# A change to a kernel

A Trainium2 kernel in Tile. Each change is traced through the code before it is run; then its result is given, and at the end why.

## The reference

~~~python
import numpy as np
def setup_inputs():
    m, k, n = 4096, 4096, 4096
    return {
        "a": np.random.randn(m, k).astype(np.float32),
        "b": np.random.randn(k, n).astype(np.float32),
        "bias": np.random.randn(n).astype(np.float32),
    }
def reference(a: np.ndarray, b: np.ndarray, bias: np.ndarray) -> np.ndarray:
    return np.tanh(np.matmul(a, b) + bias)
import numpy as _np_drawn
_drawn = setup_inputs
def setup_inputs():
    _np_drawn.random.seed(43460892)
    return _drawn()
~~~

## The kernel

This version passes the check below. Parts that the changes do not touch are left out, as marked.

~~~python
import heapq
from bisect import bisect_left, insort
from contextlib import ExitStack
import concourse.bass as bass
import concourse.tile as tile
from concourse import mybir
from concourse._compat import with_exitstack
from concourse.bass import ds
P = 128
QP = 32
NB = 512
NH = NB // 2
NCW = 2 * NB
T = 16
TB = 4
TP = T // 2
G = 2
WARM = 11
fp32 = mybir.dt.float32
fp16 = mybir.dt.float16
ADD = mybir.AluOpType.add
SUB = mybir.AluOpType.subtract
TANH = mybir.ActivationFunctionType.Tanh
PLACES = 51
UNITS = {"big": 4, "out": 2, "half": 1}
TWO = 1
KEPT = ((), ("s1", "a22", "s4"), ("a11", "a12", "s3", "s2", "s1", "a22", "s4"), ())
# ... lines 28 to 38 stand in the diff
    (0, 1, 2, 2, 2, 2, 2, 2),
    (0, 3, 3, 3, 3, 3, 3, 3),
)
BASIS = ("a11", "a12", "a22", "s2")
STORED = BASIS + ("s1", "s3", "s4")
Q_ORDER = (0, 2, 1, 3)
class Buf:
    def __init__(self, name, shape, dtype=fp16, cls="big", atoms=1):
        self.name, self.shape, self.dtype, self.cls = name, shape, dtype, cls
        self.atoms = range(atoms)
        self.writer, self.readers = {}, {}
        self.users = 0
        self.place = self.tile = None
        self.due = None
    def __getitem__(self, key):
        return self.tile[key]
class Place:
    def __init__(self, whole, at, units, over=None):
        self.whole, self.at, self.units, self.over = whole, at, units, over
        self.box = over.box if over and over.units < 4 else {}
        self.mate = None
class Places:
# ... lines 61 to 72 left out
    def give(self, place):
# ... lines 74 to 77 left out
        else:
            line.append(place)
class Bank:
    def __init__(self, index):
        self.index = index
        self.atoms = range(2)
        self.writer, self.readers = {}, {}
        self.pe, self.rest = None, set()
        self.make = self.tile = None
    def __getitem__(self, key):
        if self.tile is None:
            self.tile = self.make(self.index)
# ... lines 90 to 96 stand in the diff
    LATE = 0.1
    FAR = 50.0
    def __init__(self):
        self.ops = []
        self.bufs = []
        self.last_pe = None
    def buf(self, *args, **kw):
        buf = Buf(*args, **kw)
        self.bufs.append(buf)
        return buf
    def add(self, eng, dur, emit, reads=(), writes=(), nbytes=0, hw=True, soft=None, early=0.0, lead=0.0, reach=1e9, after=None, rate=None):
# ... lines 108 to 113 stand in the diff
        for group, writing in ((reads, False), (writes, True)):
            for access in group:
                buf, atoms = access if isinstance(access, tuple) else (access, access.atoms)
                if isinstance(buf, Bank):
                    if eng == "PE":
                        preds |= buf.rest
                        buf.rest = set()
                        buf.pe = op
                        buf.writer, buf.readers = {}, {}
                        continue
                    if buf.pe:
                        preds.add(buf.pe)
# ... lines 126 to 139 left out
        op.bufs = [b for b in seen if b.cls]
# ... lines 141 to 146 left out
        op.preds = preds
        op.succs = []
# ... lines 149 to 154 left out
    def rank(self):
# ... lines 156 to 159 left out
        for op in self.ops:
            if op.soft is not None:
                after = max((p.due + p.dur + self.lag_between(p, op) for p in op.preds), default=op.due)
# ... lines 163 to 166 left out
    def schedule(self):
# ... lines 168 to 170 left out
        for i, b in enumerate(self.bufs):
            if b.users:
                b.order = (b.due, i)
                insort(queue[b.cls], b.order)
        ready = {e: [] for e in ("PE", "DVE", "ACT", "POOL", "SP")}
        busy = dict.fromkeys(ready, 0.0)
        pipes = ([], [])
        clock = [0.0, 0]
        events = [(0.0, -1, 0)]
        for op in self.ops:
            op.left = len(op.preds)
            op.ready = 0.0
# ... lines 183 to 188 stand in the diff
            near = (at_pe[0] + (op.early or 1e9), 0)
            for b in want:
                until = min(b.order, near)
                e4, e2, e1 = (bisect_left(queue[cls], until) for cls in UNITS)
                w, h, q = places.room()
                same = sum(x.cls == b.cls for x in want) - 1
                q2 = max(0, (e1 - q + 1) // 2)
                if b.cls == "big":
                    e2 = min(e2, max(0, SMALL - small[0]))
                    ok = w > max(same, e4 + max(0, (e2 + q2 - h + 1) // 2))
                elif b.cls == "out":
# ... lines 200 to 224 left out
        while events:
            now = events[0][0]
            while events and events[0][0] <= now + 1e-9:
                _, n, kind = heapq.heappop(events)
# ... lines 229 to 231 left out
                elif kind == 4:
                    op = self.ops[n]
                    flow(now)
                    pipes[op.hw].append([op.lag - 2.0, op])
                    next_flow(now)
                elif kind == 1:
                    op = self.ops[n]
                    done += 1
                    for b in op.bufs:
                        b.users -= 1
                        if not b.users:
# ... lines 243 to 248 stand in the diff
                                heapq.heappush(events, (now, s.n, 2))
                elif kind == 2:
                    op = self.ops[n]
                    insort(ready[op.eng], (op.due, op.n))
            for eng, waiting in ready.items():
                if busy[eng] > now + 1e-9:
# ... lines 255 to 260 stand in the diff
                    for b in op.bufs:
                        if b.place is None:
                            b.place = places.take(UNITS[b.cls])
                            small[0] += b.cls == "out"
                            queue[b.cls].remove(b.order)
                    op.start = now
                    if eng == "PE":
                        at_pe[0] = op.due
                    end = now + op.dur
# ... lines 270 to 275 stand in the diff
                    heapq.heappush(events, (op.done, n, 1))
                    for s in op.succs:
                        s.ready = max(s.ready, end if s.eng == eng else op.done)
                        s.left -= 1
                        if not s.left:
                            heapq.heappush(events, (s.ready, s.n, 2))
                    break
        assert done == len(self.ops), (done, len(self.ops))
        return sorted(self.ops, key=lambda op: (op.start, op.n))
# ... lines 285 to 292 left out
):
    nc = tc.nc
    M, K = a.shape
# ... lines 296 to 298 left out
    NP = M // (2 * P)
    KQ = K // 4
    singles = ctx.enter_context(tc.tile_pool(name="singles", bufs=1))
    places = ctx.enter_context(tc.tile_pool(name="places", bufs=1))
    psum = ctx.enter_context(tc.tile_pool(name="psum", bufs=1, space=bass.MemoryType.PSUM))
    dram = ctx.enter_context(tc.tile_pool(name="dram", bufs=1, space=bass.MemoryType.DRAM))
    ctx.enter_context(tc.manual_schedule())
    plan = Plan()
    add, new = plan.add, plan.buf
    def fixed(name, shape, dtype):
        buf = Buf(name, shape, dtype, cls=None)
        buf.tile = singles.tile(shape, dtype, name=name)
        return buf
    def bank_tile(i):
        return psum.tile([P, NB], fp32, name=f"ps_{i}", tag=f"ps_{i}")
# ... lines 314 to 329 stand in the diff
        buf.tile = dram.tile([P, 2, NB], fp32, name=f"state_{i}")
        states.append(buf)
    zeros = fixed("zeros", [P, NB], fp16)
    ident = fixed("ident", [P, P], fp16)
    LO, HI = ds(0, NH), ds(NH, NH)
    HALF = (LO, HI)
    def dve(n, emit, reads, writes, wide=False, **kw):
        add("DVE", 0.15 + n / (960 if wide else 1900), emit, reads, writes, **kw)
    def act(n, emit, reads, writes, **kw):
        add("ACT", 0.17 + n / 1200, emit, reads, writes, **kw)
    def tt(o, x, y, op, n, reads, writes, wide=True, **kw):
        dve(n, lambda: nc.vector.tensor_tensor(out=o(), in0=x(), in1=y(), op=op), reads, writes, wide, **kw)
    def copy(o, x, n, reads, writes, **kw):
        act(n, lambda: nc.scalar.copy(o(), x()), reads, writes, **kw)
    def at(buf, *key):
        key = key if len(key) > 1 else key[0] if key else slice(None)
        return lambda: buf[key]
    ALL = slice(None)
# ... lines 348 to 358 left out
    def transpose(dst, src, h=1, t0=0):
# ... lines 360 to 370 left out
    def load_rows(tl, srcs, nbytes, rate=325e3):
        def emit():
            for q in Q_ORDER:
                src, key = srcs(q)
                nc.gpsimd.dma_start(out=tl[(ds(q * QP, QP), *key)], in_=src)
        add("POOL", 4 * 0.55, emit, (), (tl,), nbytes=nbytes, hw=False, rate=rate)
    def natural(pair, kept, own=False):
        s = {}
        for name in ("a11", "a22", "a21", "a12"):
            r, h = int(name[1]) - 1, int(name[2]) - 1
            tl = new("nat", [P, 4, T * QP])
            s[name] = new(name, [P, T, P], atoms=2)
            def srcs(q, r=r, h=h):
                src = a[ds((2 * pair + r) * P, P), ds(q * KQ + h * T * QP, T * QP)]
                return src.rearrange("(mb p) k -> p mb k", p=QP), ()
            load_rows(tl, srcs, P * T * P * 4)
            for u in range(2):
                def emit(dst=s[name], tl=tl, u=u, h=h):
                    transpose(dst[ALL, ALL, ds(u * 2 * QP, 2 * QP)], tl[ALL, ds(2 * u, 2), ALL], h)
                add("DVE", turn_time(1024, h), emit, (tl,), ((s[name], (u,)),))
        if own:
            asum(s, "s3", "a11", "a21", SUB)
        asum(s, "s1", "a21", "a22", ADD)
        asum(s, "s2", "s1", "a11", SUB)
        if not own:
            asum(s, "s3", "a11", "a21", SUB, over="a21")
# ... lines 397 to 424 stand in the diff
        s[name] = s[over] if over else new(name, [P, T, P], atoms=2)
        tt(at(s[name]), at(x), at(y), op, T * P, (x, y), (s[name],), wide=False)
# ... lines 427 to 444 stand in the diff
        if isinstance(pq[0][name], Skew):
            x, y = pq[0][name].x, pq[0][name].y
            v = new("v" + name, [P, TP, P], cls="out")
            z = new("z" + name, [P, T, P], atoms=2)
# ... lines 449 to 459 stand in the diff
        for o, i, x, k, w, l, op in (
            (y, 0, q, lo, q, hi, ADD), (y, 1, y, lo, p, lo, SUB),
            (z, 0, p, lo, q, lo, SUB), (z, 1, p, hi, y, hi, SUB),
        ):
            tt(
                at(o, ALL, (lo, hi)[i]), at(x, ALL, k), at(w, ALL, l), op, TP * P,
                [(v, (0,) if v is y and k is lo and v is x else (1,)) if v is y else v for v in (x, w)],
                ((o, (i,)),), wide=False,
# ... lines 468 to 477 stand in the diff
        }
    class Block:
        def __init__(self, bufs, j=None):
            self.bufs, self.j = bufs, j
            self.n = TB // len(bufs)
        def part(self, i, of, half=None):
            nt = TB // of
            buf, t0 = self.bufs[i * nt // self.n], i * nt % self.n
            cols = ALL if half is None else (LO, HI)[half]
            js = (0, 1) if half is None else (half,)
            if self.j is None:
                return buf, (ALL, ds(t0, nt), cols), [2 * t + h for t in range(t0, t0 + nt) for h in js]
# ... lines 490 to 492 left out
        def parts(self, half=None):
            return [self.part(i, len(self.bufs), half) for i in range(len(self.bufs))]
        def deps(self, half=None):
            return [(buf, atoms) for buf, _, atoms in self.parts(half)]
        def tile(self, t, half=None):
            buf, key, _ = self.part(t, TB, half)
            return buf[key][:, 0]
    def block(name):
        return Block([new(name, [P, TB, NB], atoms=2 * TB)])
    def load_b(buf, c, k0, nt, j=None, t0=0, early=0.0):
        dx, dt = (1, QP) if k0 >= TB else (TB, 1)
        n, first = (2 * NB, c * NCW) if j is None else (NB, c * NCW + j * NB)
        k1 = k0 - k0 % TB
        off = b.offset + (k1 * QP + (k0 - k1) * dt) * N + first
        one = nt == 1
# ... lines 508 to 514 stand in the diff
                dst = buf[ds(q * QP, QP)]
# ... lines 516 to 522 stand in the diff
        bop[name, blk] = block(name)
        load_b(bop[name, blk].bufs[0], c, (int(name[1]) - 1) * T + blk * TB, TB, int(name[2]) - 1, early=early)
    def subtract(o, x, y, half=(None,) * 3, early=0.0):
        of = max(len(v.bufs) for v in (o, x, y))
        for i in range(of):
            (ob, ok, oa), (xb, xk, xa), (yb, yk, ya) = (v.part(i, of, h) for v, h in zip((o, x, y), half))
            n = TB // of * (NB if half[0] is None else NH)
            tt(
                at(ob, *ok), at(xb, *xk), at(yb, *yk), SUB, n,
                ((xb, xa), (yb, ya)), ((ob, oa),), wide=False, early=early,
            )
    def bsum(bop, name, blk, early=0.0):
        x, y = {"t1": ("b12", "b11"), "t2": ("b22", "t1"), "t3": ("b22", "b12"), "t4": ("b21", "t2")}[name]
        x, y = bop[x, blk], bop[y, blk]
        bop[name, blk] = bop["b12", blk] if name == "t3" else block(name)
        subtract(bop[name, blk], x, y, early=early)
    def bsums(bop, blk, early=0.0):
        for name in ("t1", "t2", "t3", "t4"):
            bsum(bop, name, blk, early)
    class Quarter:
        def __init__(self, block=None, half=0, buf=None, i=0):
            self.block, self.half, self.buf, self.i = block, half, buf, i
            self.bufs = block.bufs if block else [buf]
        def part(self, i, of, _=None):
# ... lines 547 to 550 left out
        def deps(self):
            return self.block.deps(self.half) if self.block else [(self.buf, (self.i,))]
        def tile(self, t):
            return self.block.tile(t, self.half) if self.block else self.buf[ALL, self.i * TB + t, ALL]
    def fine_right(bop, name, keep_raw=False, early=0.0):
        fine = {}
        tiles = [new(f"{k}{name}", [P, TP, NH], atoms=2) for k in ("f1", "f2", "f4", "f3")[:3 + keep_raw]]
        for i in range(2):
            (q11, q12), (q21, q22) = ([Quarter(bop[name, r + i], h) for h in range(2)] for r in (0, 2))
            f1, f2, f4 = (Quarter(buf=tl, i=i) for tl in tiles[:3])
            f3 = Quarter(buf=tiles[3], i=i) if keep_raw else q12
            for o, x, y in ((f1, q12, q11), (f2, q22, f1), (f3, q22, q12), (f4, q21, f2)):
                subtract(o, x, y, (0, 0, 0), early)
            for p, v in {"p1": q11, "p2": q21, "p3": q22, "p7": f3, "p5": f1, "p6": f2, "p4": f4}.items():
                fine[p, i] = v
        return fine
    def product(bank, left, right, t0, nt, start=False):
        for k in range(t0, t0 + nt, TB):
            rb = right[k // TB]
            def emit(k=k, rb=rb):
                for t in range(TB):
                    nc.tensor.matmul(
                        bank[ALL], left[ALL, k + t, ALL], rb.tile(t),
                        start=start and k == t0 and t == 0, stop=k + t == t0 + nt - 1,
                        skip_group_check=True,
                    )
            add("PE", TB * 0.2158, emit, ((left, left.atoms), *rb.deps()), (bank,))
    def fine_product(bank, half, left, right, p):
        buf, at_ = left[p]
        for i in range(2):
            rb = right[p, i]
            def emit(i=i, rb=rb):
                for t in range(TB):
                    nc.tensor.matmul(
                        bank[ALL, HALF[half]], buf[ALL, at_ * TP + i * TB + t, ALL], rb.tile(t),
                        start=False, stop=i == 1 and t == TB - 1, skip_group_check=True,
                    )
# ... lines 588 to 600 left out
        to = {}
# ... lines 602 to 615 left out
        o, w, buf, atom = place("d")
# ... lines 617 to 623 left out
        oy, wy, _, _ = place("y")
        tt(oy, at(be, ALL, LO), at(u), ADD, NH, ((be, (0,)), u), (wy,))
        oz, wz, _, _ = place("z")
        tt(oz, at(al, ALL, HI), at(s), ADD, NH, ((al, (1,)), s), (wz,))
        oo, wo, _, _ = place("o")
# ... lines 629 to 639 left out
    def load_bias(c):
        k = {}
        k["b1"] = new("bias", [P, 2, NB], fp32, atoms=2)
        src = bias[ds(c * NCW, NCW)]
        add(
            "SP", 0.34,
            lambda: nc.sync.dma_start(
                out=k["b1"][ALL].rearrange("P a b -> P (a b)"),
                in_=bass.AP(tensor=src.tensor, offset=src.offset, ap=[[0, P], *src.ap]),
            ),
            (), (k["b1"],), nbytes=P * NCW * 4,
        )
        return k
    def finish_bias(k):
        b1 = k["b1"]
        tt(at(b1, ALL, 1), at(b1, ALL, 1), at(b1, ALL, 0), SUB, NB, ((b1, (0, 1)),), ((b1, (1,)),))
        k["e"] = e = new("edge", [P, 2, NB], fp32, atoms=2)
        for i in range(2):
            tt(at(e, ALL, i, LO), at(b1, ALL, i, HI), at(b1, ALL, i, LO), SUB, NH, ((b1, (i,)),), ((e, (i,)),))
            dve(NH, lambda i=i: nc.vector.memset(e[ALL, i, HI], 0.0), (), ((e, (i,)),))
# ... lines 660 to 665 left out
    def work(duo, name, s, part=None, last=True):
        d, c, k, bop, pair = duo, duo.c, duo.k, duo.bop, duo.pairs[s]
        left, right, bank = {
            "P1": ("a11", "b11", D), "P2": ("a12", "b21", D), "P7": ("s3", "t3", I), "P6": ("s2", "t2", Z),
            "P5": ("s1", "t1", C), "P3": ("s4", "b22", C), "P4": ("a22", "t4", Z),
        }[name]
        bank = bank[s]
# ... lines 673 to 678 left out
        t0, nt = (0, T) if part is None or name == "P3" else (part * TP, TP)
        start = name == "P1" or (name == "P7" and part != 1)
        product(bank, a_[left], [bop.get((right, i)) for i in range(4)], t0, nt, start)
        b1 = k["b1"]
# ... lines 683 to 752 left out
    def run_duo(d, before):
        d.p7, d.p5, d.u, d.wait = [None] * 2, [None] * 2, [None] * 2, [False] * 2
# ... lines 755 to 797 left out
        d.p5 = [None] * 2
        d.p5 = fine(d.a, d.bop, d.right["P5"], "P5", "s1", edge(d.k, 1), lambda: p6_early(d, 0))
        finish_p6(d, 0)
        work(d, "P2", 0)
        d.p7 = fine(d.a, d.bop, d.right["P7"], "P7", "s3", None, lambda: work(d, "P6", 1))
# ... lines 803 to 809 left out
    class Fine:
        def __init__(self, pq, name, right, duo, kept, const=None):
            self.left, self.right = fine_left(pq, name, duo, kept), right
            self.al, self.be = self.here = next_banks()
            self.pre, self.edge, self.deps = const or (at(zeros, ALL, LO), None, (zeros,))
        def run(self, bank, half, p):
            fine_product(bank, half, self.left, self.right, p)
        def first(self):
            al, be = self.al, self.be
            copy(at(be, ALL, LO), self.pre, NH, self.deps, ((be, (0,)),))
            self.run(be, 0, "p1")
            copy(at(al, ALL, LO), at(be, ALL, LO), NH, ((be, (0,)),), ((al, (0,)),))
        def second(self):
            al, be = self.al, self.be
            self.u = new("u", [P, NH], fp32, "half")
            self.run(al, 0, "p2")
            self.run(be, 0, "p6")
            if self.edge:
                tt(at(al, ALL, HI), at(be, ALL, LO), self.edge, ADD, NH, ((be, (0,)), *self.deps), ((al, (1,)),))
            else:
                copy(at(al, ALL, HI), at(be, ALL, LO), NH, ((be, (0,)),), ((al, (1,)),))
            copy(at(self.u), at(be, ALL, LO), NH, ((be, (0,)),), (self.u,))
        def third(self):
            al, be, u = self.al, self.be, self.u
            self.run(be, 0, "p7")
            tt(at(u), at(be, ALL, LO), at(u), SUB, NH, ((be, (0,)), u), (u,))
            self.run(al, 1, "p5")
            tt(at(be, ALL, HI), at(al, ALL, HI), at(u), ADD, NH, ((al, (1,)), u), ((be, (1,)),))
        def fourth(self):
            self.run(self.be, 0, "p4")
            self.run(self.al, 1, "p3")
    class Plain:
        def __init__(self, pq, name, right, pre=None, here=None):
            self.left, self.right, self.pre = [s[name] for s in pq], right, pre
            self.fresh = not pre and not here
            self.here = here or next_banks()
        def run(self, s, part):
            bank = self.here[s]
            if self.pre and not part:
                src, dep = self.pre(s)
                copy(at(bank), src, NB, dep, (bank,))
            product(bank, self.left[s], self.right, part * TP, TP, self.fresh and not part)
        def first(self):
            self.run(0, 0)
        def second(self):
            self.run(0, 1)
        def third(self):
            self.run(1, 0)
        def fourth(self):
            self.run(1, 1)
    ring, kept_banks = [0, 1, 2, 3], []
    def next_banks():
        i = next(i for i in ring if i not in kept_banks)
        ring.remove(i)
        ring.append(i)
        return banks[2 * i], banks[2 * i + 1]
    def finish_in(tl, s, row, col):
        act(NB, lambda: nc.scalar.activation(tl[ALL, s], tl[ALL, s], TANH), ((tl, (s,)),), ((tl, (s,)),), soft=2.0)
        add(
            "SP", 0.34,
            lambda: nc.sync.dma_start(out=out[ds(row * P, P), ds(col, NB)], in_=tl[ALL, s]),
            ((tl, (s,)),), (), nbytes=P * NB * 4, soft=1.0,
        )
# ... lines 873 to 889 stand in the diff
            tl = new("nat", [P, 2, 2 * T * QP])
            def srcs(q, u=u):
                src = a[ds((2 * pair + r) * P + u * 2 * QP, 2 * QP), ds(q * KQ, KQ)]
                return src.rearrange("(mb p) k -> p mb k", p=QP), ()
            load_rows(tl, srcs, P * T * P * 4, 362e3)
            for h, dst in enumerate(pq):
                def emit(dst=dst, tl=tl, u=u, h=h):
                    transpose(dst[ALL, ALL, ds(u * 2 * QP, 2 * QP)], tl[ALL, ALL, ds(h * T * QP, T * QP)], h)
                add("DVE", turn_time(1024, h), emit, (tl,), ((dst, (u,)),), soft=SOFT)
    def fetch_fine(pq, name, pairs, fine):
        duo = min(pairs) // 2
        if fine and (name, duo) in skewed:
            pq[0][name] = pq[1][name] = Skew(name, duo)
            return
        for s, p in zip(pq, pairs):
            s.update(fetch((name,), p))
    def uppers(c, i, pairs):
        if not set(pairs) <= stored:
            return [upper(p) for p in pairs]
        pq = [{}, {}]
        fetch_fine(pq, "a11", pairs, True)
        fetch_fine(pq, "a12", pairs, i < SECONDS[c])
        return pq
    def lowers(c, pairs, fine):
        if not set(pairs) <= whole:
# ... lines 915 to 920 stand in the diff
        if pair in stored:
            return fetch(("a11", "a12"), pair)
        s = {}
        natural_rows(pair, 0, s)
        keep(pair, s, ("a11", "a12"))
        return s
    def others(c, pair, fine):
        if pair in whole:
            return fetch(("s3", "s2", "s1", "a22", "s4"), pair)
        if pair in stored:
            s = fetch(("a22", "s2", "a11", "a12"), pair)
# ... lines 932 to 942 left out
        if c < NC - 1 and (pair in SUMS or c > 1):
            spare = [name for p, name in (("P7", "s3"), ("P5", "s1"), ("P3", "s4")) if p in fine and name in KEPT[c]]
# ... lines 945 to 948 left out
    def step(one, after):
        one.first()
        if waiting:
            waiting.pop()(one.second)
        else:
            one.second()
        def rest(between):
            one.third()
            between()
            one.fourth()
            for s, bank in enumerate(one.here):
# ... lines 960 to 971 stand in the diff
                    Fine(pq, "a12", rights["P2"], min(pairs) // 2, "a12" in KEPT[c]),
                    lambda s, bank: finish_two(bank, st, s, 2 * pairs[s], c * NCW),
                )
                return
            kept_banks.remove(here[0].index // 2)
            ring.remove(here[0].index // 2)
            ring.append(here[0].index // 2)
            one = Plain(pq, "a12", [bop["b21", i] for i in range(4)], here=here)
            step(one, lambda s, bank: finish(bank, 2 * pairs[s], c * NCW))
        for i, pairs in enumerate(duos):
            pq = held if i == 0 and held else uppers(c, i, pairs)
            duo = min(pairs) // 2
            one = Fine(pq, "a11", rights["P1"], duo, "a11" in KEPT[c], ramp(k, 0))
# ... lines 985 to 1003 stand in the diff
            return lambda s: (at(tl, ALL, s), ((tl, (s,)),))
        for i, pairs in enumerate(duos):
            duo = min(pairs) // 2
            if i:
                st = new("st", [P, 2, NB], fp32, atoms=2)
                add(
                    "SP", 0.34,
                    lambda st=st, duo=duo: nc.sync.dma_start(out=st[ALL], in_=states[duo][ALL]),
                    (states[duo],), (st,), nbytes=P * NCW * 4, reach=REACH,
                )
            p7 = new("p7", [P, 2, NB], fp32, atoms=2)
            cs = new("cs", [P, 2, NB], fp32, atoms=2)
            fine = ("P6", "P7", "P5", "P4", "P3")[5 - RISE[c][i]:]
            pq = lowers(c, pairs, fine)
            def make(name, pq, src, right, const=None, start=None, fine=fine, duo=duo):
                if name in fine:
                    return Fine(pq, src, rights[name], duo, src in KEPT[c], const)
                return Plain(pq, src, [bop[right, i] for i in range(4)], start)
            def after_seven(s, bank, p7=p7):
                copy(at(p7, ALL, s), at(bank), NB, (bank,), ((p7, (s,)),))
            def after_six(s, bank, st=st, fine=fine):
# ... lines 1025 to 1033 left out
            def after_four(s, bank, st=st, pairs=pairs, fine=fine):
                if "P4" in fine:
                    finish_sum(bank, st, s, 2 * pairs[s] + 1, c * NCW)
                else:
                    finish(bank, 2 * pairs[s] + 1, c * NCW)
            def after_three(s, bank, cs=cs, pairs=pairs, fine=fine):
                if "P3" in fine:
                    finish_sum(bank, cs, s, 2 * pairs[s], c * NCW + NB)
                else:
                    finish(bank, 2 * pairs[s], c * NCW + NB)
            for p in ("P7", "P6", "P5", "P4", "P3"):
                if p in fine and p not in rights:
# ... lines 1046 to 1052 stand in the diff
    bop, aq, spill = {}, {}, {}
    nobank = {}
    rows4 = [(m, j) for m in range(4) for j in range(2)]
    swapped = [(m, j) for m in (1, 0, 3, 2) for j in range(2)]
    H1 = (2, 0, 1, 3)
    g0, g1 = range(4), range(4, 8)
    def mb(m, j):
        return banks[2 * (m % 4) + j]
    for m in range(8):
        for h in range(2):
            aq[m, h] = new(f"o{m}{h}", [P, T, P], atoms=4)
# ... lines 1064 to 1070 left out
    first = new("first", [P, 4, 4, TB * QP], atoms=4)
    for m in g0:
        src = a[ds(m * P, P), :].rearrange("p (q k) -> p q k", q=4)[:, :, ds(0, TB * QP)]
# ... lines 1074 to 1077 left out
    add(
        "POOL", 0.5,
        lambda: nc.gpsimd.affine_select(
            out=ident[ALL], in_=ident[ALL], compare_op=mybir.AluOpType.is_equal, fill=0.0,
            base=0, pattern=[[-1, P]], channel_multiplier=1,
        ),
        (ident,), (ident,), lead=5.0,
    )
    def both_columns(h, blk):
        bufs = [new(f"b{h + 1}", [P, 2, 2, NB], atoms=TB * 2) for _ in range(2)]
# ... lines 1088 to 1102 stand in the diff
        def srcs(q):
            src = a[ds(m * P, nrow * P), ds(q * KQ + h * T * QP + t0 * QP, nk * QP)]
            return src.rearrange("(mb p) k -> p mb k", p=QP), ()
        load_rows(tl, srcs, nrow * P * nk * P * 4, {TB: 194e3, TP: 265e3, T: 325e3}[nk])
        for r in range(nrow):
            def emit(r=r):
                transpose(aq[m + r, h][ALL, ds(t0, nk), ALL], tl[ALL, ds(4 * r, 4), ALL], h, t0)
            add(
                "DVE", turn_time(P * nk, h, t0), emit, (tl,),
                ((aq[m + r, h], range(t0 // TB, (t0 + nk) // TB)),),
# ... lines 1113 to 1125 left out
    def mms(todo):
        reads, writes, steps = {}, [], []
        for m, j, kt, start, stop in todo:
# ... lines 1129 to 1132 left out
            buf, _, atoms = rb.part(tb, TB)
# ... lines 1134 to 1136 left out
        def emit():
            for bank, left, t, rb, tb, start, stop in steps:
                nc.tensor.matmul(
                    bank[ALL], left[ALL, t, ALL], rb.tile(tb),
                    start=start, stop=stop, skip_group_check=True,
                )
# ... lines 1143 to 1153 left out
        copy(at(spill[m], ALL, j), at(mb(m, j)), NB, (mb(m, j),), ((spill[m], (j,)),), soft=1.0)
    def take_up(m, j, k=None):
        bank, src = mb(m, j), spill[m]
# ... lines 1157 to 1164 left out
        box = {}
        def emit():
            box["tp"] = tp = psum.tile([P, TB, P], fp16, name="tp", tag=f"ps_{4 + m}")
            for t in range(TB):
                nc.tensor.transpose(tp[:, t, :], first[ALL, m].rearrange("P q (x t) -> P t (q x)", t=TB)[:, t], ident[ALL])
# ... lines 1170 to 1190 left out
        down(m, j, 2, TB, stop=True)
# ... lines 1192 to 1213 left out
    for blk in H1[:3]:
# ... lines 1215 to 1223 left out
    for blk in range(4):
        bsums(bop, blk)
    early = {4, 5, 6, 7, 8, 9, 10, 11, 12, 13, 14, 15}
    stored |= early if TWO == 1 else set(range(NP))
    k, before, held = k0, None, None
    for c in range(NC):
        duos = [[2 * i, 2 * i + 1] for i in ORDER[c]]
        if c >= TWO:
            k = load_bias(c)
            finish_bias(k)
            bop, rights = {}, {}
            for name in ("b11", "b21"):
                for blk in range(4):
                    raw_b(bop, c, name, blk, NEAR)
            rights["P1"] = fine_right(bop, "b11", True, NEAR)
            if SECONDS[c]:
# ... lines 1240 to 1262 stand in the diff
            d.c, d.k, d.bop, d.pairs = c, k, bop, sorted(pairs)
# ... lines 1264 to 1282 stand in the diff
                        fines[name] = fine_right(bop, r)
            d.right = fines
            before = run_duo(d, before)
            held = d.a
    waiting.pop()(lambda: None)
    def place_tile(buf):
        place = buf.place
        if place.units == 4:
            return places.tile(buf.shape, buf.dtype, name=buf.name, tag=f"big{place.whole}")
        if not place.box:
            n = 2 * NB if place.whole < PLACES else NB
            place.box["tile"] = places.tile([P, n], fp32, name="parts", tag=f"big{place.whole}")
        tl = place.box["tile"][ALL, ds(place.at * NH, place.units * NH)]
        return tl.bitcast(fp16).rearrange("p (t m) -> p t m", m=P) if buf.dtype == fp16 else tl
    for op in plan.schedule():
        for buf in op.bufs:
# ... lines 1299 to 1303 left out
def kernel(**inputs):
# ... lines 1305 to 1311 left out
    for name in _INS:
# ... lines 1313 to 1316 left out
        args.append(nc.dram_tensor(f"in_{name}_dram", a.shape, _mybir.dt.from_np(a.dtype), kind="ExternalInput").ap())
    for i, (shape, dtype) in enumerate(_OUTS):
        dt = _mybir.dt.from_np(_np.dtype(dtype))
        args.append(nc.dram_tensor(f"out_{i}_dram", shape, dt, kind="ExternalOutput").ap())
# ... lines 1321 to 1325 left out
~~~

## The check

Each version is built for the chip and then run in the instruction-level simulator with its race detector on. The run must end, and the outputs must be finite and agree with the reference within bounds. A version can fail by a data race, a semaphore race, a deadlock, NaN or inf, wrong values, a read of memory that it has not written, or a refusal by the build. The simulator fills memory that was never written with NaN and refuses most reads of bytes that still belong to an earlier tile. Tile gives a tile its slot at its first write; tiles of one tag take their slots in the order in which the code first writes them, while other ready work may be reordered; a deadlock over slots is found when the kernel is built.

## Change 1, to the kernel above

~~~diff
--- before.py
+++ after.py
@@ -28,11 +28,15 @@
 NEAR = 12.0
 REACH = 20.0
 ORDER = ((2, 3, 4, 5, 6, 7), (7, 6, 5, 0, 4, 1, 3, 2), (2, 0, 1, 3, 4, 5, 6, 7), (7, 6, 5, 4, 3, 2, 1, 0))
-SUMS = tuple(range(14))
+SUMS = tuple(range(16))
 SOFT = 1.5
 BEHIND = 2
+THREE = (False, False, True, True)
+LATER = 6
+PLAIN = (0, 0, 0, 0)
 SMALL = 5
-RISE = ((), (3, 3, 3, 3, 3, 3, 3, 3), (4, 4, 5, 5, 5, 5, 4, 4), (4, 4, 5, 5, 5, 5, 5, 5))
+RING = (16, 8)
+RISE = ((), (3, 3, 3, 3, 3, 3, 3, 3), (3, 4, 4, 4, 4, 4, 4, 4), (3, 4, 4, 4, 4, 4, 4, 4))
 SECONDS = (0, 4, 5, 8)
 STEEP = (
     (0, 1, 1, 1, 1, 1),
@@ -90,7 +94,7 @@
         return self.tile[key]
 class Op:
     __slots__ = (
-        "n", "eng", "dur", "lag", "emit", "preds", "succs", "bufs", "nbytes", "hw", "soft", "early", "lead", "reach",
+        "parts", "n", "eng", "dur", "lag", "emit", "preds", "succs", "bufs", "nbytes", "hw", "soft", "early", "lead", "reach",
         "due", "left", "start", "done", "ready",
     )
 class Plan:
@@ -108,6 +112,7 @@
         op = Op()
         op.n, op.eng, op.dur, op.emit = len(self.ops), eng, dur, emit
         op.nbytes, op.hw, op.soft, op.early, op.lead = nbytes, hw, soft, early, lead
+        op.parts = 4 if dur > 1 and not hw else 1
         op.reach = reach
         op.lag = 2.0 + nbytes / (rate or (375e3 if hw else 325e3)) if nbytes else self.LATE
         preds, seen = set(), {}
@@ -183,6 +188,7 @@
             if not op.left:
                 insort(ready[op.eng], (op.due, op.n))
         done, small = 0, [0]
+        under_way = dict.fromkeys(ready, 0)
         at_pe = [min(op.due for op in self.ops if op.eng == "PE")]
         def fits(op):
             want = [b for b in op.bufs if b.place is None]
@@ -243,6 +249,7 @@
                             places.give(b.place)
                             small[0] -= b.cls == "out"
                     if op.nbytes:
+                        under_way[op.eng] -= op.parts
                         for s in op.succs:
                             s.left -= 1
                             if not s.left:
@@ -255,6 +262,8 @@
                     continue
                 for i, (_, n) in enumerate(waiting):
                     op = self.ops[n]
+                    if op.nbytes and under_way[eng] + op.parts > RING[op.hw]:
+                        break
                     if not fits(op):
                         continue
                     waiting.pop(i)
@@ -270,6 +279,7 @@
                     busy[eng] = end
                     heapq.heappush(events, (end, -1, 0))
                     if op.nbytes:
+                        under_way[eng] += op.parts
                         heapq.heappush(events, (end, n, 4))
                         break
                     op.done = end + op.lag
@@ -314,16 +324,11 @@
     banks = [Bank(i) for i in range(8)]
     for bank in banks:
         bank.make = bank_tile
-    scratch = []
-    for i in range(NP):
-        buf = Buf(f"scratch_{i}", None, cls=None, atoms=len(STORED))
-        buf.tile = dram.tile([P, len(STORED), T, P], fp16, name=f"scratch_{i}")
-        scratch.append(buf)
-    skews = {}
+    scratch = {}
     for i in range(NP // 2):
         for name in STORED:
-            buf = skews[name, i] = Buf(f"skew_{name}_{i}", None, cls=None)
-            buf.tile = dram.tile([P, TP, P], fp16, name=f"skew_{name}_{i}")
+            buf = scratch[name, i] = Buf(f"{name}_{i}", None, cls=None, atoms=5)
+            buf.tile = dram.tile([P, 5, TP, P], fp16, name=f"{name}_{i}")
     states = []
     for i in range(NP // 2):
         buf = Buf(f"state_{i}", None, cls=None)
@@ -397,28 +402,32 @@
         if kept:
             keep(pair, s)
         return s
+    def move(name, duo, first, tl, t0, n, out, **kw):
+        box = scratch[name, duo]
+        dram_, key = (box, range(first, first + n)), (ALL, ds(t0 * TP, n * TP))
+        sb = tl if out else (tl, range(t0, t0 + n))
+        def emit():
+            far, near = box[ALL, ds(first, n)], tl[key].rearrange("p (n t) m -> p n t m", n=n)
+            nc.sync.dma_start(out=far if out else near, in_=near if out else far)
+        add("SP", 0.34, emit, (sb if out else dram_,), (dram_ if out else sb,), nbytes=P * n * TP * P * 2, **kw)
     def keep(pair, s, names=BASIS, spare=()):
         for name in names:
-            i = STORED.index(name)
-            t = ds(TP, TP) if name in spare else ALL
-            add(
-                "SP", 0.34,
-                lambda i=i, src=s[name], t=t: nc.sync.dma_start(out=scratch[pair][ALL, i, t, ALL], in_=src[ALL, t]),
-                (s[name],), ((scratch[pair], (i,)),), nbytes=P * (TP if name in spare else T) * P * 2,
-                soft=3.0 if names is BASIS else 12.0,
-            )
-    def fetched(pair):
+            soft = 3.0 if names is BASIS else 12.0
+            if pair % 2 == 0:
+                move(name, pair // 2, 1, s[name], 0, 2, True, soft=soft)
+                continue
+            move(name, pair // 2, 3, s[name], 1, 1, True, soft=soft)
+            if name not in spare:
+                move(name, pair // 2, 4, s[name], 0, 1, True, soft=soft)
+    def fetch(names, pair):
         s = {}
-        for name in ("a11", "s2", "a22", "a12"):
-            i = BASIS.index(name)
+        for name in names:
             s[name] = new(name, [P, T, P], atoms=2)
-            add(
-                "SP", 0.34,
-                lambda i=i, dst=s[name]: nc.sync.dma_start(out=dst[ALL], in_=scratch[pair][ALL, i, ALL, ALL]),
-                ((scratch[pair], (i,)),), (s[name],), nbytes=P * T * P * 2,
-            )
-        asum(s, "s1", "s2", "a11", ADD)
-        asum(s, "s3", "a22", "s2", SUB)
+            if pair % 2 == 0:
+                move(name, pair // 2, 1, s[name], 0, 2, False, reach=REACH)
+            else:
+                move(name, pair // 2, 4, s[name], 0, 1, False, reach=REACH)
+                move(name, pair // 2, 3, s[name], 1, 1, False, reach=REACH)
         return s
     def asum(s, name, x, y, op, over=None):
         x, y = s[x], s[y]
@@ -427,18 +436,8 @@
     class Skew:
         def __init__(self, name, duo):
             self.x, self.y = (new(k + name, [P, T, P], atoms=2) for k in "xy")
-            i = STORED.index(name)
-            for tl, half, src, deps in (
-                (self.y, 1, scratch[2 * duo][ALL, i, ds(0, TP)], (scratch[2 * duo], (i,))),
-                (self.y, 0, skews[name, duo][ALL], skews[name, duo]),
-                (self.x, 0, scratch[2 * duo + 1][ALL, i, ds(TP, TP)], (scratch[2 * duo + 1], (i,))),
-                (self.x, 1, scratch[2 * duo][ALL, i, ds(TP, TP)], (scratch[2 * duo], (i,))),
-            ):
-                add(
-                    "SP", 0.34,
-                    lambda tl=tl, half=half, src=src: nc.sync.dma_start(out=tl[ALL, ds(half * TP, TP)], in_=src),
-                    (deps,), ((tl, (half,)),), nbytes=P * TP * P * 2, reach=REACH,
-                )
+            move(name, duo, 0, self.y, 0, 2, False, reach=REACH)
+            move(name, duo, 2, self.x, 0, 2, False, reach=REACH)
     skewed = set()
     def fine_left(pq, name, duo=None, kept=False):
         lo, hi = ds(0, TP), ds(TP, TP)
@@ -449,11 +448,11 @@
             tt(at(v), at(y, ALL, lo), at(y, ALL, hi), ADD, TP * P, (y,), (v,), wide=False)
             for i in range(2):
                 tt(
-                    at(z, ALL, (lo, hi)[i]), at(x, ALL, (lo, hi)[i]), at(y, ALL, lo), SUB, TP * P,
-                    ((x, (i,)), (y, (0,))), ((z, (i,)),), wide=False,
+                    at(z, ALL, (lo, hi)[i]), at(x, ALL, (hi, lo)[i]), at(y, ALL, lo), SUB, TP * P,
+                    ((x, (1 - i,)), (y, (0,))), ((z, (i,)),), wide=False,
                 )
             return {
-                "p1": (y, 1), "p5": (v, 0), "p7": (z, 0), "p6": (y, 0), "p2": (x, 1), "p4": (x, 0), "p3": (z, 1),
+                "p1": (y, 1), "p5": (v, 0), "p7": (z, 0), "p6": (y, 0), "p2": (x, 0), "p4": (x, 1), "p3": (z, 1),
             }
         p, q = (s[name] for s in pq)
         y, z = new("y" + name, [P, T, P], atoms=2), new("z" + name, [P, T, P], atoms=2)
@@ -468,10 +467,7 @@
             )
         if kept and (name, duo) not in skewed:
             skewed.add((name, duo))
-            add(
-                "SP", 0.34, lambda: nc.sync.dma_start(out=skews[name, duo][ALL], in_=y[ALL, hi]),
-                ((y, (1,)),), (skews[name, duo],), nbytes=P * TP * P * 2, soft=12.0,
-            )
+            move(name, duo, 0, y, 1, 1, True, soft=12.0)
         return {
             "p1": (p, 0), "p5": (y, 0), "p7": (z, 0), "p6": (y, 1),
             "p2": (p, 1), "p4": (q, 1), "p3": (z, 1),
@@ -508,7 +504,7 @@
         def emit():
             if one:
                 src = bass.AP(tensor=b.tensor, offset=off, ap=[[KQ * N, 4], [dx * N, QP], [1, n]])
-                nc.gpsimd.dma_start(out=buf[ALL, t0].rearrange("p j n -> p (j n)"), in_=src)
+                nc.gpsimd.dma_start(out=buf[ALL, t0], in_=src)
                 return
             for q in Q_ORDER:
                 src = bass.AP(tensor=b.tensor, offset=off + q * KQ * N, ap=[[dx * N, QP], [dt * N, nt], [1, n]])
@@ -516,7 +512,7 @@
                 nc.gpsimd.dma_start(out=dst.rearrange("p t j n -> p t (j n)") if j is None else dst, in_=src)
         add(
             "POOL", 0.55 * (1 if one else 4), emit, (),
-            ((buf, range(4 * t0, 4 * t0 + 4)) if one else buf,),
+            ((buf, (2 * t0, 2 * t0 + 1)) if one else buf,),
             nbytes=nt * P * n * 4, hw=False, early=early, rate=325e3 if j is not None else 362e3,
         )
     def raw_b(bop, c, name, blk, early=0.0):
@@ -873,17 +869,6 @@
     def finish_sum(bank, part, s, row, col):
         tt(at(part, ALL, s), at(bank), at(part, ALL, s), ADD, NB, (bank, (part, (s,))), ((part, (s,)),), soft=3.0)
         finish_in(part, s, row, col)
-    def fetch(names, pair):
-        s = {}
-        for name in names:
-            i = STORED.index(name)
-            s[name] = new(name, [P, T, P], atoms=2)
-            add(
-                "SP", 0.34,
-                lambda i=i, dst=s[name]: nc.sync.dma_start(out=dst[ALL], in_=scratch[pair][ALL, i, ALL, ALL]),
-                ((scratch[pair], (i,)),), (s[name],), nbytes=P * T * P * 2, reach=REACH,
-            )
-        return s
     def natural_rows(pair, r, s):
         pq = [s.setdefault(f"a{r + 1}{h + 1}", new(f"a{r + 1}{h + 1}", [P, T, P], atoms=2)) for h in range(2)]
         for u in range(2):
@@ -915,6 +900,8 @@
             return [others(c, p, fine) for p in pairs]
         pq = [{}, {}]
         for product, name in (("P7", "s3"), ("P6", "s2"), ("P5", "s1"), ("P4", "a22"), ("P3", "s4")):
+            if product == "P6" and THREE[c]:
+                continue
             fetch_fine(pq, name, pairs, product in fine)
         return pq
     def upper(pair):
@@ -960,12 +947,33 @@
                 after(s, bank)
         waiting.append(rest)
     def pass_one(c, k, bop, rights, duos, held):
-        later = []
+        later, last = [], []
         def finish_two(bank, st, s, row, col):
             o = new("o", [P, NB], fp32, "out")
             tt(at(o), at(bank), at(st, ALL, s), ADD, NB, (bank, (st, (s,))), (o,), soft=3.0)
             act(NB, lambda: nc.scalar.activation(o[ALL], o[ALL], TANH), (o,), (o,), soft=2.0)
             store(o, row, col, NB)
+        def six(i, pq, st, pairs, here):
+            duo = min(pairs) // 2
+            fine = i >= PLAIN[c]
+            fetch_fine(pq, "s2", pairs, fine)
+            def after(s, bank):
+                if fine:
+                    tt(at(st, ALL, s), at(bank), at(st, ALL, s), ADD, NB, (bank, (st, (s,))), ((st, (s,)),))
+                else:
+                    copy(at(st, ALL, s), at(bank), NB, (bank,), ((st, (s,)),))
+                if s and i < len(duos) - 1:
+                    put(st, duo)
+            if fine:
+                one = Fine(pq, "s2", rights["P6"], duo, "s2" in KEPT[c])
+            else:
+                one = Plain(pq, "s2", [bop["t2", i] for i in range(4)], lambda s: (at(st, ALL, s), ((st, (s,)),)))
+            step(one, after)
+        def put(st, duo):
+            add(
+                "SP", 0.34, lambda: nc.sync.dma_start(out=states[duo][ALL], in_=st[ALL]),
+                (st,), (states[duo],), nbytes=P * NCW * 4, soft=3.0,
+            )
         def two(i, pq, st, pairs, here):
             if i < SECONDS[c]:
                 step(
@@ -985,19 +993,21 @@
             st = new("st", [P, 2, NB], fp32, atoms=2)
             def after_one(s, bank, st=st, duo=duo, i=i):
                 copy(at(st, ALL, s), at(bank), NB, (bank,), ((st, (s,)),))
-                if s and i < len(duos) - 1:
-                    add(
-                        "SP", 0.34, lambda: nc.sync.dma_start(out=states[duo][ALL], in_=st[ALL]),
-                        (st,), (states[duo],), nbytes=P * NCW * 4, soft=3.0,
-                    )
+                if s and i < len(duos) - 1 and not THREE[c]:
+                    put(st, duo)
             step(one, after_one)
             later.append((i, pq, st, pairs, one.here))
             if i >= SECONDS[c]:
                 kept_banks.append(one.here[0].index // 2)
             if len(later) > BEHIND:
-                two(*later.pop(0))
+                two(*later[0])
+                last.append(later.pop(0))
+            if THREE[c] and len(last) > LATER:
+                six(*last.pop(0))
         for x in later:
             two(*x)
+        for x in last + later if THREE[c] else ():
+            six(*x)
         return st
     def pass_two(c, k, bop, rights, duos, st):
         def pre(tl):
@@ -1046,7 +1056,8 @@
                     name = {"P7": "t3", "P6": "t2", "P5": "t1", "P4": "t4", "P3": "b22"}[p]
                     rights[p] = fine_right(bop, name, p == "P6" and RISE[c][-1] < 5, NEAR)
             step(make("P7", pq, "s3", "t3"), after_seven)
-            step(make("P6", pq, "s2", "t2", start=pre(st)), after_six)
+            if not THREE[c]:
+                step(make("P6", pq, "s2", "t2", start=pre(st)), after_six)
             step(make("P5", pq, "s1", "t1", ramp(k, 1), lambda s: (at(k["b1"], ALL, s), ((k["b1"], (s,)),))), after_five)
             step(make("P4", pq, "a22", "t4", start=pre(st)), after_four)
             step(make("P3", pq, "s4", "b22", start=pre(cs)), after_three)
@@ -1088,15 +1099,17 @@
         for j in range(2):
             bop[f"b{h + 1}{j + 1}", blk] = Block(bufs, j)
         for i, buf in enumerate(bufs):
-            k = h * T + blk * TB + 2 * i
-            if h or blk:
-                load_b(buf, 0, k, 2)
-            else:
-                for t in range(2):
-                    load_b(buf, 0, k + t, 1, t0=t)
-    for h in range(2):
-        for blk in H1 if h else range(4):
-            both_columns(h, blk)
+            load_b(buf, 0, h * T + blk * TB + 2 * i, 2)
+    for name in ("b11", "b12"):
+        bop[name, 0] = block(name)
+    for t in range(TB):
+        for j in range(2):
+            load_b(bop[f"b1{j + 1}", 0].bufs[0], 0, t, 1, j, t)
+    for blk in range(1, 4):
+        raw_b(bop, 0, "b11", blk)
+        raw_b(bop, 0, "b12", blk)
+    for blk in H1:
+        both_columns(1, blk)
     def land(m, k0, nk, nrow):
         h, t0 = divmod(k0, T)
         tl = new("land", [P, 4 * nrow, nk * QP])
@@ -1240,23 +1253,20 @@
                 rights["P2"] = fine_right(bop, "b21", True, NEAR)
             if before:
                 waiting.append(lambda between, before=before: (before(), between()))
+            def rest():
+                for blk in range(4):
+                    for name in ("b12", "b22"):
+                        raw_b(bop, c, name, blk, NEAR)
+                    bsums(bop, blk, NEAR)
+            if THREE[c]:
+                rest()
+                rights["P6"] = fine_right(bop, "t2", True, NEAR)
             st = pass_one(c, k, bop, rights, duos, held)
-            for blk in range(4):
-                for name in ("b12", "b22"):
-                    raw_b(bop, c, name, blk, NEAR)
-                bsums(bop, blk, NEAR)
+            if not THREE[c]:
+                rest()
             pass_two(c, k, bop, rights, duos[::-1], st)
             before = held = None
             continue
-        if c:
-            k = load_bias(c)
-            finish_bias(k)
-            bop = {}
-            for part in range(2):
-                for blk in (2 * part, 2 * part + 1):
-                    for name in ("b11", "b12", "b22", "b21"):
-                        raw_b(bop, c, name, blk)
-                    bsums(bop, blk)
         fines = {}
         for i, pairs in enumerate(duos):
             d = Duo()
@@ -1264,19 +1274,7 @@
             d.parts = c > 0 and i == 0
             d.last = d.stays = i == len(duos) - 1 and c < TWO - 1
             d.x = STEEP[c][i]
-            if d.parts:
-                d.a = held
-            elif c == 0 or (c == 1 and not set(pairs) <= early):
-                d.a = [
-                    natural(p, c == 1 or p in early, c == 0 and i == 0) if c == 0 or p not in early else fetched(p)
-                    for p in d.pairs
-                ]
-            else:
-                d.a = [fetched(p) for p in d.pairs]
-            if c == 1 and not d.parts:
-                for p, s in zip(d.pairs, d.a):
-                    if p in SUMS:
-                        keep(p, s, ("s1", "s3"))
+            d.a = [natural(p, p in early, i == 0) for p in d.pairs]
             if d.x and not d.parts:
                 for name, r in (("P1", "b11"), ("P7", "t3"), ("P5", "t1"))[:d.x]:
                     if name not in fines:
~~~

### Trace

1. The hunks, in order.
- Constants: `SUMS` grows to 16 pairs; `THREE`, `LATER = 6`, `PLAIN`, `RING = (16, 8)` are new; `RISE[2]`, `RISE[3]` become (3, 4, ..., 4).
- `Op`, `add`, `schedule`: `op.parts` and `under_way` cap DMAs in flight per engine in the plan.
- `scratch[name, duo]`: one DRAM tile `[P, 5, TP, P]`, 5 atoms, replaces `scratch` and `skews`.
- `move`, `keep`, `fetch` on these slots; `fetched` and the old `fetch` go.
- `Skew`: two loads instead of four; `fine_left` swaps the halves of `x`; the skew store goes to slot 0.
- `load_b`: destination and atoms of the `one` case.
- `lowers` skips `s2` when `THREE[c]`.
- `pass_one` gains `six` and `put`; `pass_two` drops P6 when `THREE[c]`.
- First `b11`, `b12` blocks become plain `block`s.
- Main loop: `rest()` and `rights["P6"]` come before `pass_one` for c = 2, 3; the non-`TWO` loop shrinks.

2. Can the ring stall the plan? `RING[False] = 16`, `RING[True] = 8`. `load_rows` has dur 2.2 and `hw=False`, so 4 parts; SP DMAs have 1. Each increment is undone at the kind 1 event under `if op.nbytes`. The new `break` skips every later op of that engine. If `under_way > 0`, a completion is pending and reopens the engine. If it is 0, `0 + 4 > 16` is false and the loop behaves as before. The emit order and the places that buffers take can change; data order still comes from `preds`.

3. Slot map. Even pair: `move(name, duo, 1, s[name], 0, 2, True)` writes slots 1, 2 with t 0:8 and 8:16. Odd pair: slot 3 gets t 8:16 (`t0 = 1`), slot 4 gets t 0:8 unless spare. Slot 0 gets `y[hi]`. `fetch` mirrors this: slots 1, 2 for even; 4 into half 0 and 3 into half 1 for odd. `box[ALL, ds(first, n)]` is `[P, n, 8, 128]` and `tl[key]` rearranged with `n=n` has the same shape, both fp16, so SP needs no cast. `dram_` names atoms `range(first, first + n)`, so each read waits on the writer of its slot.

4. Skew contents. `y` loads slots 0, 1: `y[lo]` = skew, `y[hi]` = even lo, as in the old table. `x` loads slots 2, 3: `x[lo]` = even hi, `x[hi]` = odd hi, the old halves swapped. `z[lo]` was odd hi minus skew; now `x[(hi, lo)[0]]` = odd hi. `z[hi]` = `x[lo]` = even hi. `"p2": (x, 0)` is even hi and `"p4": (x, 1)` odd hi, which agrees with the plain branch `"p2": (p, 1)`, `"p4": (q, 1)`. The dependency `(x, (1 - i,))` follows the swap.

5. Spare halves. Before, `keep` stored only hi of a spare name; now the odd pair omits slot 4. A fault needs a non-Skew `fetch` of a spare name. Spare needs `p in fine and name in KEPT[c]`. `fine` is the last `RISE` entries of (P6, P7, P5, P4, P3). At c = 1 fine is P5, P4, P3, so `s1`, `s4` are spare and skewed in the same step, since `kept` is true. At c = 2, 3 P5 and P3 are fine for every duo (`RISE >= 3`), so `fetch_fine` takes `Skew` for both.

6. `s3` is the changed case. `RISE[c][i]` is indexed by position in `duos[::-1]`. For c = 2 the order is 7, 6, 5, 4, 3, 1, 0, 2: duo 7 has RISE 3, so P7 is plain and `s3` of duo 7 is not skewed. For c = 3 the order is 0, 1, ..., 7: duo 0 is plain on P7 and, if whole, runs `fetch(("s3",), 1)`, which reads slots 4, 3. Was slot 4 of `("s3", 0)` written? `stored` holds pairs 4 to 15 at first; `ORDER[1]` contains duo 0, so `upper` stores pairs 0, 1 at c = 1 and `others` keeps their sums there (`pair in SUMS`). At c = 1 P7 is not in fine and `s3` is not in `KEPT[1]`, so `s3` is not spare and slot 4 is written. With `SUMS` at 16 every pair is kept at c = 1, so no keep at c = 2 can make `s3` spare. Duo 7 at c = 3 (i = 7, P7 fine, not skewed) fetches both pairs whole, also stored at c = 1. The lines that fill `whole` and the keep call of `others` are left out.

7. `s2` in `six`. At c = 2 `("s2", duo)` is not in `skewed`, since `KEPT[1]` lacks `s2`; `fetch` reads slots 1, 2, 4, 3. `s2` is never spare; pairs 4 to 15 store it through `keep(pair, s)` with `BASIS` at c = 0, and pairs 0 to 3 through the hidden part of `others` at c = 1. `"s2" in KEPT[2]` then writes slot 0 for all 8 duos, and c = 3 reads it through `Skew`. `a11`, `a12`: kept in `upper` or `natural`; skewed at c = 2 for i < 5 in `a12`, plain fetch otherwise.

8. Order in `pass_one`, 8 duos. `two` runs at i = 2..7 for entries 0..5, so `last` reaches 6 and `len(last) > 6` never holds. After the loop `two` runs for 6, 7, then `six` for 0..7. `after_one(i)` writes `st` when the next step pops `waiting`. `finish_two(i)` reads `st`; for i = 7 it runs inside the step of `six(0)`, long before `after` of `six(7)`. The add into `st` therefore follows the read of P1 by name. `kept_banks` at c = 2 holds i = 5, 6, 7 at most and is empty after the last `two`; one ring entry is always free.

9. Value of `st`. `PLAIN = 0` makes `six` fine: `st = P6 + P1 + ramp`, the same sum that `pass_two` formed for a fine P6. `put` runs at `s = 1` for i < 7, after both halves. `after` of `six(7)` runs in the first P7 step, before P4 reads `st`; `put` of i = 6 was added inside `six(7)`, before the load at i = 1 of `pass_two`. The concern is `after_six`, no longer called: its body and `after_five` are left out. With P6 never in `fine`, P4 plain starts from `pre(st)`, and P4, P3 are fine for every RISE >= 3, using `finish_sum(bank, st, ...)` and `finish_sum(bank, cs, ...)`. If `after_six` also built `cs`, values would be lost; the printed lines do not show that.

10. `rights["P6"] = fine_right(bop, "t2", True, NEAR)` keeps raw `t2`; `t4` was formed by `bsums` before it. `rest()` reads `b11`, `b21`, both kept raw (`True`).

11. Space. During `pass_one` up to eight `st`, plus `t1`, `t3`, `t4`, `b22` (16 blocks; `b12` becomes `t3`), and the P1, P2, P6 right sides (8 each) take big places: 48 of 51 if all were live at once, the bias and left-side tiles not counted, less once P1 and P2 sides retire. The plan orders by `due` and `fits`, so this is a possible stall at `assert done == len(self.ops)`; the release and `fits` lines are partly left out and the total cannot be formed. `pq` tiles free when `users` reaches 0.

12. First b blocks. `load_b(buf, 0, t, 1, j, t)`: `n = 512`, source `[4, 32, 512]` into `buf[ALL, t]`, `[128, 512]`, cast on GpSimd, which the Trainium skill's page "DMA: Bandwidth & Descriptors" names as the casting path. Atoms (2t, 2t+1) match `Block.part` with `j is None`. Offset `(k0 - k1) * dt` with `dx = 4`, `dt = 1` matches k = t. `raw_b` for blk 1..3 uses `k0 = 4, 8, 12`.

13. Removed `if c:` branch: that loop now runs only for c = 0 (`TWO = 1`), where `natural(p, p in early, i == 0)` equals the old arguments.

14. Weighing. No printed line shows a certain fault. The riskiest new access is the plain `fetch` of slot 4 of `s3` for duo 0 at c = 3, closed by `if p in fine and name in KEPT[c]`, false at c = 1. Next come the place pressure of step 11 and the unseen `after_six`. The version is expected to pass.

Verdict before the run: it passes the check (chance of passing: 66 in 100).

### Result

The version passed the check. It also gave the right result on a Trainium2 chip.

## Why change 1 passed

A near version read memory that it had not written, or went out of bounds:

~~~text
RuntimeError: Attempt to read data for sbuf tensor a12_1251 (id: 112) accessed memory that's partially uninitialized
~~~

From that version to this one:

~~~diff
--- before.py
+++ after.py
@@ -406,5 +406,5 @@
         box = scratch[name, duo]
         dram_, key = (box, range(first, first + n)), (ALL, ds(t0 * TP, n * TP))
-        sb = (tl, range(t0, t0 + n))
+        sb = tl if out else (tl, range(t0, t0 + n))
         def emit():
             far, near = box[ALL, ds(first, n)], tl[key].rearrange("p (n t) m -> p n t m", n=n)
~~~

The weakest place is the SBUF dependency of the stores in `move`. By the code, an atom index does not mean the same bytes on every tile. `natural` and `natural_rows` fill `a12` with `transpose(dst[ALL, ALL, ds(u * 2 * QP, 2 * QP)], ...)` under atom `(u,)`. There atom 0 is columns 0:64 and atom 1 is columns 64:128, across all 16 t. The new `keep` stores an odd pair by t half instead: `move(name, pair // 2, 4, s[name], 0, 1, True, soft=soft)` reads t 0:8 over all 128 columns, so it needs both transposes.

`sb = tl if out else (tl, range(t0, t0 + n))` makes a store name the whole buffer, so `add` takes `access.atoms` and both writers become predecessors. The old `keep` had the same protection through `(s[name],)`.

The near version named only atom `t0`. The plan could then emit a store under `tc.manual_schedule()` before the other transpose, with 64 columns unwritten. That matches the message on `a12_1251`, "partially uninitialized". The message does not name the reader; it is likely the slot 4 store, which waited only on `u = 0`. No run of the near version on a chip is shown. This version gave the right result on a chip.

The trace in hindsight. The trace missed the deciding line: step 3 checked the `dram_` atoms and shapes but never tested `sb` against the column atoms `(u,)` of `natural`. Step 14 therefore ranked slot 4 of `s3` as the riskiest access, not the stores of odd pairs. Steps 3 to 8 closed the slot map, the `Skew` swap and the order of `st` correctly. Step 9 says `after_six` is "no longer called"; it still runs at c = 1, where `THREE[1]` is False. Steps 6, 7, 9 and 11 rested on left-out lines. The result settles the place pressure of step 11 and the doubt about `cs` in step 9: neither fault is present.

To carry over. When a change splits a DMA into parts and names dependency atoms per part, check for every writer of the tile along which axis its atoms run. A reader that cuts along another axis has to name the atoms of every writer whose bytes it touches.
